# A change to a kernel

A Trainium2 kernel in Tile. Each change is traced through the code before it is run; then its result is given, and at the end why.

## The inputs

From the reference program:

~~~python
D_MODEL = 1024
BATCH = 1
SEQ = 256
DEPTH = 1
D_MIX = D_MODEL
D_CONF = D_MIX // 4
D_ATT = D_MIX // 4
D_SC = D_MIX // 4
D_POOL = D_MIX - D_CONF - D_ATT - D_SC
HEAD_DIM = 64
N_ATT_HEADS = D_ATT // HEAD_DIM
CONF_KERNEL = 31
SC_KERNEL = 3
POOL_WINDOWS = (2, 4, 8, 16)
N_POOL_GROUPS = len(POOL_WINDOWS)
POOL_GROUP_DIM = D_POOL // N_POOL_GROUPS
D_FF = 4 * D_MODEL
D_PLE = 256
Q_BLOCK = 128
EPS = 1e-6
SPLITS = (2 * D_CONF, D_ATT, D_ATT, D_ATT, N_ATT_HEADS, D_SC, D_SC, D_SC, D_POOL)
D_IN = sum(SPLITS)
SPLIT_IDX = tuple(int(s) for s in np.cumsum(SPLITS)[:-1])
DEPTH_2 = 2
N_EVEN = (DEPTH_2 + 1) // 2
N_ODD = DEPTH_2 // 2
ROPE_THETA = 10000.0
MLA_HEADS = 8
MLA_Q_LORA = 384
MLA_KV_LORA = 256
MLA_NOPE = 64
MLA_ROPE = 32
MLA_V = 64
DIFF_HEADS = 4
DIFF_HD = 64
DIFF_V = 2 * DIFF_HD
A_IN = MLA_Q_LORA + MLA_KV_LORA + MLA_ROPE + 2 * DIFF_HEADS * 2 * DIFF_HD + DIFF_HEADS * DIFF_V
A_MIX = MLA_HEADS * MLA_V + DIFF_HEADS * DIFF_V
SSM_HEADS = 8
def setup_inputs(seed=0):
    out = dict(first_inputs(seed))
    for name, value in second_inputs(seed + 1).items():
        if name != "x":
            out[name + "_2"] = value
    return out
def setup_inputs(seed=0):
    import zlib
    import numpy as np
    out = dict(_drawn_inputs(seed))
    spreads = {}
    factors = {'b_forget': 8.0,
     'conf_ln_g': 2.872,
     'conf_ln_b': 7.677,
     'pool_scale': 2.773,
     'g_ple_pre': 5.235,
     'a_q_norm_2': 8.0,
     'a_kv_norm_2': 8.0,
     'a_lq1_2': 5.757,
     'a_lk1_2': 200.0,
     'a_subln_2': 9.11,
     's_conv_b_2': 6.762,
     's_d_2': 200.0,
     's_norm_2': 39.65,
     'h_g_norm_2': 72.714,
     'h_lower_bound_2': 8.0,
     'norm_ffn_2': 5.936,
     'a_lq2_2': 5.433,
     'a_lk2_2': 4.901,
     's_dt_bias_2': 8.0,
     's_a_log_2': 8.0}
    for name, (base, spread) in spreads.items():
        noise = np.random.default_rng([zlib.crc32(name.encode()), seed]).standard_normal(out[name].shape)
        drawn = base * np.exp(spread * noise) if base else spread * noise
        out[name] = jnp.asarray(drawn.astype(out[name].dtype))
    for name, factor in factors.items():
        out[name] = (out[name] * factor).astype(out[name].dtype)
    return out
~~~

## The kernel

This version passes the check below. Parts that the changes do not touch are left out, as marked.

~~~python
from contextlib import ExitStack
import numpy as np
import concourse.bass as bass
import concourse.tile as tile
from concourse import mybir
F32 = mybir.dt.float32
F32R = mybir.dt.float32r
U32 = mybir.dt.uint32
AF = mybir.ActivationFunctionType
ALU = mybir.AluOpType
AX = mybir.AxisListType
P = 128
D = 1024
HD = 512
# ... lines 15 to 26 stand in the diff
def tall(cols, kt, step):
    return [(c, (k, min(k + step, kt))) for c in cols for k in range(0, kt, step)]
def spans(*ends):
# ... lines 30 to 37 stand in the diff
U_ATT = tall(C_ATT, 8, 2)
U_UQ = tall(spans(384, 768), 3, 2)
U_UKV = tall(spans(1024), 2, 1)
# ... lines 41 to 58 left out
class Net:
    def __init__(self, ctx, tc, I, out):
        self.tc, self.nc, self.I, self.out = tc, tc.nc, I, out
        ep = lambda n, b, **k: ctx.enter_context(tc.tile_pool(name=n, bufs=b, **k))
# ... lines 63 to 69 stand in the diff
        for b in range(NB):
# ... lines 71 to 77 stand in the diff
        self.bg = [[], []]
    def late_consts(self):
        nc = self.nc
        self.tri = self.const("tri", [P, P], self.I["c_tri"])
        self.negm = self.const("negm", [P, P], self.I["c_neg"])
        one = self.cst.tile([P, 8], F32, name="one")
        nc.gpsimd.memset(one, 1.0)
        self.ones = one[:, 0:1].to_broadcast([P, P])
        self.mhalf = self.cst.tile([P, 8], F32, name="mhalf")
        nc.gpsimd.memset(self.mhalf, -0.5)
    def const(self, name, shape, src, dt=F32):
# ... lines 89 to 94 left out
    def t(self, tag, shape, dt=F32):
        return self.wk.tile(shape, dt, tag=tag, name=self.name(tag), bufs=self.bufs.get(tag, 1))
    def s(self, n=8, p=P):
        return self.sm.tile([p, n], F32, tag="s", name=self.name("s"))
    def psum(self, tag, shape=(P, 512)):
        return self.ps.tile(list(shape), F32, tag=tag, name=self.name("p" + tag), bufs={"A": 6, "T": 2}[tag])
# ... lines 101 to 105 left out
    def gain(self, name):
        g = self.gp.tile([P, D], F32, tag="g", name=self.name("g"))
        self.nc.sync.dma_start(g, self.I[name].partition_broadcast(P))
        return g
    def pack(self, tag, total, items):
        t = self.t(tag, [P, total])
        o, out = 0, []
        for name, shape, bc in items:
            n = int(np.prod(shape))
            v = t[:, o:o + n]
            o += n
            if name is not None:
                self.nc.sync.dma_start(v, self.I[name].partition_broadcast(P) if bc else self.I[name])
            if len(shape) > 1:
                ax = "abcd"[:len(shape)]
                v = v.rearrange("p (" + " ".join(ax) + ") -> p " + " ".join(ax), **dict(zip(ax, shape)))
            out.append(v)
        assert o <= total, (tag, o, total)
        return out
    def rstd(self, ss, n, N):
        g = self.nc.gpsimd
        m, r = self.s(), self.s()
        g.tensor_scalar(m[:, :n], ss, 1.0 / N, EPS, op0=ALU.mult, op1=ALU.add)
        g.tensor_tensor(r[:, :n], m[:, :n], self.mhalf[:, :n], ALU.pow)
        return r
    def sumsq(self, src, out, scale=1.0):
        j = self.t("t2", [P, src.shape[-1]])
        self.nc.scalar.activation(j, src, AF.Square, scale=scale, accum_out=out)
    def tr4(self, srcs):
        ps = self.psum("T", [P, 4, P])
# ... lines 136 to 142 left out
    def tsplit(self, src, n, hl):
        ps = self.tr4([src[:, i * P:(i + 1) * P] for i in range(n)])
        self.split((hl[0][:, :n, :], hl[1][:, :n, :]), ps[:, :n, :])
# ... lines 146 to 149 left out
    def enter(self, b, h):
        nc = self.nc
# ... lines 152 to 198 stand in the diff
        raw = self.wp.tile([P, SLOT], F32, tag="raw", name=f"raw{i}", bufs=NRAW)
        nc.sync.dma_start(raw[:, :n], src)
        hi = self.wp.tile([P, SLOT], F32R, tag="whi", name=f"whi{i}", bufs=NSPLIT)
# ... lines 202 to 218 left out
    def chunks(self, name, units):
        src = self.I[name]
        o, out = 0, []
        for p in units:
            u = p[-1]
            n = usize(u)
            out.append((src[o:o + P * n].rearrange("(p n) -> p n", p=P), n, p))
            o += P * n
        return out
# ... lines 228 to 291 stand in the diff
    def log1pexp(self, x, n):
        nc = self.nc
        v = nc.vector
        a, u, d, r, z, s2, p, o = (self.s() for _ in range(8))
        v.scalar_tensor_tensor(a[:, :n], x, -1.0, x, op0=ALU.mult, op1=ALU.max)
        nc.scalar.activation(u[:, :n], a[:, :n], AF.Exp, scale=-1.0)
        v.tensor_scalar(d[:, :n], u[:, :n], 2.0, None, op0=ALU.add)
        v.reciprocal(r[:, :n], d[:, :n])
# ... lines 300 to 305 stand in the diff
        v.tensor_tensor(o[:, :n], p[:, :n], z[:, :n], ALU.mult)
        return o
    def soft(self, sc, out, G, scale):
        nc = self.nc
        mx, nm, sm, rs = self.s(), self.s(), self.s(), self.s()
# ... lines 311 to 317 left out
    def keysT(self, S, heads, kb, eng):
        tp = self.tr4([S(h)[:, kb * P:(kb + 1) * P] for h in heads])
# ... lines 320 to 322 left out
    def proj(self, name):
        st = self.st
        def fn(b, pay, w):
            ((c0, c1), (k0, k1)) = pay[0]
            h = c0 // HD
            if k0 == 0:
# ... lines 329 to 335 stand in the diff
        v = nc.vector
        st = self.st
# ... lines 338 to 349 left out
        def conf(b, ps):
# ... lines 351 to 377 left out
            yield
            tp = self.tr4([xn[:, 0:128], xn[:, 128:256]])
# ... lines 380 to 385 stand in the diff
                    nc.tensor.matmul(po[:, m, :], wpw[:, k, m * P:(m + 1) * P], su[:, k, :], start=k == 0, stop=k == 1)
            self.split(self.part(st[b]["ct"][0], 0, 2), po[:, 0:2, :])
        def forget(b, ps):
            c = self.t("t1", [P, 256])
            nc.scalar.activation(c, ps[:, 0:256], AF.Copy, scale=self.R[b])
            st[b]["scc"] = c
# ... lines 392 to 398 stand in the diff
            pc = self.psum("T")
# ... lines 400 to 402 left out
            cq = self.s()
# ... lines 404 to 410 left out
            ckm = self.t("t2", [P, 4, P])
# ... lines 412 to 418 stand in the diff
            q = self.t("t2", [P, 512])
# ... lines 420 to 433 stand in the diff
                w = pss[:, 0:2 * K].rearrange("p (a k) -> p a k", a=2)
                nc.tensor.matmul(w, QT[:, i, :], KTz[:, i, :, 0:K], start=True, stop=True)
                for j in range(2):
                    h = 2 * i + j
                    if b:
                        v.scalar_tensor_tensor(S[:, j, 0:P], w[:, j, 0:P], cq[:, h:h + 1], ck0[:, h, :],
# ... lines 440 to 455 stand in the diff
                for kb in range(b + 1):
                    nc.tensor.matmul(po[o:o + 64, h // 2, :], V[:, kb, h * 64:(h + 1) * 64], PT[kb][:, h, :],
# ... lines 458 to 461 left out
            for g in range(4):
# ... lines 463 to 466 left out
                if b:
# ... lines 468 to 473 stand in the diff
                nc.tensor.matmul(po[o:o + 64, g // 2, :], wpl[o:o + 64, g // 2, :], dT[o:o + 64, g // 2, :],
                                 start=True, stop=True)
            for m in range(2):
                hi, lo = (t[:, 2 + m, :] for t in st[b]["ct"][1])
# ... lines 478 to 480 left out
        def sconv(b, ps):
            tt = self.t("t2", [P, 512])
            v.scalar_tensor_tensor(tt[:, 0:256], ps[:, 0:256], self.R[b], st[b]["scc"], op0=ALU.mult, op1=ALU.mult)
            nc.scalar.activation(tt[:, 256:512], ps[:, 256:512], AF.Copy, scale=self.R[b])
# ... lines 485 to 490 stand in the diff
                v.tensor_scalar(a, cT[:, g, b * P:b * P + P], wsc[:, g, 0:1], None, op0=ALU.mult)
# ... lines 492 to 498 stand in the diff
            (c0, c1), (k0, k1) = pay[0]
# ... lines 500 to 506 left out
            if k1 == 8:
                self.task(b, parts[[c[0] for c in C_IN1].index(c0)](b, ps))
        return fn
# ... lines 510 to 515 stand in the diff
                if k0 == 0:
# ... lines 517 to 528 stand in the diff
                    st[b]["dn", h] = self.psum("A")
                rr = st[b]["r", j]
# ... lines 531 to 537 stand in the diff
        st = self.st
        def fn(b, pay, w):
# ... lines 540 to 560 left out
            if k1 == 8:
                sg = self.t("t2", [P, HD])
# ... lines 563 to 573 stand in the diff
                rr = st[b]["r", j]
                if k0 == 0:
                    st[b]["dn"] = [self.psum("A") for _ in range(2)]
                for h in range(2):
# ... lines 578 to 584 stand in the diff
            ps = st[b]["up"]
# ... lines 586 to 597 stand in the diff
        v = nc.vector
        st = self.st
# ... lines 600 to 602 left out
        DV = self.t("P4b", [P, 2, 512])
        rope, qn, kvn, sub, lv, kpe = self.pack("P6", 1536, [
# ... lines 605 to 642 left out
        def dqk(name):
            def run(b, ps):
                t = self.t("t2", [P, 8, 64])
                rot(t, ps.rearrange("p (n w) -> p n w", n=8), 8, 32, self.R[b], rope[:, b, 64:128], rope[:, b, 128:192])
                yield
                f = t.rearrange("p n w -> p (n w)")
                tp = self.tr4([f[:, i * P:(i + 1) * P] for i in range(4)])
                if name == "q":
                    st[b]["dq"] = self.t("t2", [P, 4, P])
                    nc.scalar.activation(st[b]["dq"], tp, AF.Copy)
# ... lines 653 to 658 stand in the diff
            w = ps[:, 0:G * K].rearrange("p (g k) -> p g k", g=G)
# ... lines 660 to 670 stand in the diff
                                 DKz[:, h, :, 0:K], start=True, stop=True)
# ... lines 672 to 681 stand in the diff
                        nc.tensor.matmul(po[:, i, :], PT[:, 2 * kb + i, :], DV[:, kb, h * P:(h + 1) * P],
                                         start=kb == 0, stop=kb == b)
# ... lines 684 to 701 stand in the diff
            nc.scalar.activation(Q[:, :, 0:64], q[:, :, 0:64], AF.Copy)
            rot(Q[:, :, 64:96], q[:, :, 64:96], 4, 16, 1.0, rope[:, b, 0:32], rope[:, b, 32:64])
            yield
            tp = self.tr4([Q[:, h, :] for h in range(4)])
# ... lines 706 to 708 left out
        def ukv(b, i, ps):
# ... lines 710 to 714 left out
            yield
# ... lines 716 to 721 stand in the diff
            for h0 in range(0, 4, G):
                pss = self.psum("A")
                for h in range(G):
# ... lines 725 to 735 stand in the diff
                for kb in range(b + 1):
# ... lines 737 to 743 stand in the diff
            if name == "in":
                if c0 == 0 and k0 == 0:
                    st[b]["ct"] = [self.xhalf(), self.xhalf()]
                if k0 == 0:
                    st[b]["acc"] = self.psum("A")
                ps = st[b]["acc"][:, :n]
# ... lines 750 to 760 stand in the diff
                if k1 == 3:
# ... lines 762 to 767 stand in the diff
                    self.mm3(st[b]["kv"][h], lambda k: (x[0][:, k, :], x[1][:, k, :]), range(k0, k1), w, 1024, h * HD,
                             h * HD + HD, k0 == 0, k1 == 2)
# ... lines 770 to 772 left out
    def mixer3(self, _):
        nc = self.nc
        v, gp = nc.vector, nc.gpsimd
        st = self.st
# ... lines 777 to 798 left out
        def evict(b, ps):
            t = self.t("t2", [P, 512])
            nc.scalar.activation(t, ps, AF.Copy, scale=self.R[b])
            return [t[:, i * P:(i + 1) * P] for i in range(4)]
        def hf(b, ps):
            t = evict(b, ps)
            yield
# ... lines 806 to 811 stand in the diff
                v.tensor_scalar(T[:, h, :], T[:, h, :], lb[:, 4 + h:5 + h], lb[:, h:h + 1], op0=ALU.mult, op1=ALU.add)
                v.tensor_scalar(k[:, h, :], k[:, h, :], lb[:, 4 + h:5 + h], None, op0=ALU.mult)
# ... lines 814 to 821 stand in the diff
                    nc.tensor.matmul(p[:, h, :], k[:, h, :], q[:, h, :], start=True, stop=True)
                return p
# ... lines 824 to 829 stand in the diff
# ... lines 830 to 834 left out
                t0, t1 = T4[:, :, 0, 0:1], T4[:, :, 1, 0:1]
                v.tensor_tensor(q4[:, :, 1, :], q4[:, :, 1, :], t0.to_broadcast([P, m, n]), ALU.mult)
                gp.tensor_tensor(k4[:, :, 0, :], k4[:, :, 0, :], t1.to_broadcast([P, m, n]), ALU.mult)
# ... lines 838 to 851 stand in the diff
            for h in range(4):
                c = slice(h * P, (h + 1) * P)
# ... lines 854 to 856 left out
            o = self.t("t2", [P, 4, P])
            nc.scalar.activation(o, p, AF.Copy)
# ... lines 859 to 865 stand in the diff
        def hg(b, ps):
# ... lines 867 to 873 stand in the diff
                t = evict(b, ps)
                yield
                tp = self.tr4(t)
                gs = slice(4 * half, 4 * half + 4)
                nc.scalar.activation(XB[:, gs, b, 3:], tp, AF.Copy)
                if b == 0:
                    nc.scalar.activation(XB[:, gs, 1, 0:3], tp[:, :, P - 3:], AF.Copy)
                c = self.t("t2", [P, 4, P])
                for i in range(4):
                    g = 4 * half + i
                    a = c[:, i, :]
# ... lines 885 to 893 stand in the diff
                    nc.scalar.activation(st[b]["xs"], tp.rearrange("p a b -> p (a b)"), AF.Copy)
                    return
                pcb = self.psum("T", [P, 4, P])
                for g in range(2):
                    nc.tensor.matmul(pcb[:, g, :], c[:, g, :], c[:, 2 + g, :], start=True, stop=True)
                st[b]["cbm"] = self.t("t1", [P, 2, P])
                v.tensor_tensor(st[b]["cbm"], pcb[:, 0:2, :], self.tri.unsqueeze(1).to_broadcast([P, 2, P]), ALU.mult)
                if b == 0:
                    gp.tensor_copy(B0, c[:, 0:2, :])
                else:
                    p2 = self.psum("T", [P, 4, P])
                    for g in range(2):
# ... lines 906 to 911 stand in the diff
            nc.scalar.activation(z[:, 0:256], ps[:, 0:256], AF.Silu, scale=self.R[b])
# ... lines 913 to 919 stand in the diff
            gp.memset(ap[:, 8:], 0.0)
            v.tensor_tensor(ap[:, 0:8], dt, ah, ALU.mult)
            p = self.psum("T", [P, 4, P])
# ... lines 923 to 938 stand in the diff
                E = self.t("t2", [P, 4, P])
# ... lines 940 to 943 left out
# ... lines 944 to 949 stand in the diff
# ... lines 950 to 972 left out
        def fin(b, ps):
# ... lines 974 to 990 stand in the diff
            if c0 == 0 and k0 == 0:
                st[b]["ct"] = [self.xhalf(), self.xhalf()]
            if k0 == 0:
                st[b]["acc"] = self.psum("A")
            ps = st[b]["acc"][:, :n]
            self.mm3(ps, self.xof(b), range(k0, k1), w, n, 0, n, k0 == 0, k1 == 8)
# ... lines 997 to 1004 stand in the diff
# ... lines 1005 to 1015 left out
def _chunks(w, units):
    out = []
    for (n0, n1), (k0, k1) in units:
        c = w[k0 * P:k1 * P, n0:n1].reshape(k1 - k0, P, n1 - n0)
        out.append(c.transpose(1, 0, 2).reshape(-1))
    return out
# ... lines 1022 to 1051 left out
def prepare(inp):
    a = {k: np.asarray(v) for k, v in inp.items()}
    o = _consts()
    cat = lambda parts: np.concatenate(parts)
# ... lines 1056 to 1058 left out
    ix = np.r_[0:512, 1796:2052, 1280:1284, 512:1024, 1024:1280, 2052:2308, 1284:1796]
    o["w_in"] = cat(_chunks(w[:, ix], U_IN1))
    o["w_out"] = cat(_chunks(a["w_out"][0], U_SQ))
# ... lines 1062 to 1072 stand in the diff
    for l in range(2):
        o[f"w_ffn2_{l}"] = cat([_chunks(a[names[u[0]]][l], u[2:])[0] for u in ffn2_units()])
# ... lines 1075 to 1091 left out
def kernel(**inputs):
# ... lines 1093 to 1096 left out
    I = {k: nc.dram_tensor(f"in_{k}", v.shape, mybir.dt.from_np(v.dtype), kind="ExternalInput").ap()
# ... lines 1098 to 1103 left out
~~~

## The check

Each version is built for the chip and then run in the instruction-level simulator with its race detector on. The run must end, and the outputs must be finite and agree with the reference within bounds. A version can fail by a data race, a semaphore race, a deadlock, NaN or inf, wrong values, a read of memory that it has not written, or a refusal by the build. The simulator fills memory that was never written with NaN and refuses most reads of bytes that still belong to an earlier tile. Tile gives a tile its slot at its first write; tiles of one tag take their slots in the order in which the code first writes them, while other ready work may be reordered; a deadlock over slots is found when the kernel is built.

## Change 1, to the kernel above

~~~diff
--- before.py
+++ after.py
@@ -15,12 +15,11 @@
 NB = 2
 EPS = 1e-6
 SLOT = 1024
-NSPLIT = 10
+NSPLIT=8
 NRAW = 4
-LAG = 6
-PUMP = 1
+LAG=4
 XBUFS = 6
-T2BUFS = 12
+T2BUFS=19
 T1BUFS = 8
 def usize(u):
     return (u[0][1] - u[0][0]) * (u[1][1] - u[1][0])
@@ -30,8 +29,8 @@
     return list(zip((0,) + ends[:-1], ends))
 C_IN1 = spans(512, 772, 1284, 1796, 2308)
 C_SQ = spans(512, 1024)
-C_ATT = spans(384, 672, 1184, 1696, 2208)
-C_REC = spans(512, 1024, 1536, 2048, 2560, 2824, 3080, 3592)
+C_ATT = spans(288, 672, 1184, 1696, 2208)
+C_REC = spans(264, 776, 1288, 1800, 2312, 2824, 3080, 3592)
 U_IN1 = tall(C_IN1, 8, 2)
 U_SQ = tall(C_SQ, 8, 2)
 U_PP = tall(spans(1024), 2, 1)
@@ -63,7 +62,7 @@
         self.cst, self.wp, self.hp = ep("cst", 1), ep("wp", 1), ep("hp", 1)
         self.xp, self.gp, self.wk, self.sm = ep("xp", XBUFS), ep("gp", 2), ep("wk", 1), ep("sm", 48)
         self.ps = ep("ps", 1, space=bass.MemoryType.PSUM)
-        self.bufs = {"t2": T2BUFS, "t1": T1BUFS}
+        self.bufs = {"t2": T2BUFS, "t1": T1BUFS, "PT": 2}
         self.n = 0
         nc = self.nc
         self.H = [self.hp.tile([P, D], F32, name=f"H{b}") for b in range(NB)]
@@ -71,7 +70,7 @@
             for h in range(2):
                 c = slice(h * HD, (h + 1) * HD)
                 nc.sync.dma_start(self.H[b][:, c], I["x"][b * P:(b + 1) * P, c])
-        self.g_in = self.gain(LAYERS[0][1])
+        self.g_first = self.gain(LAYERS[0][1])
         self.ident = self.const("ident", [P, P], I["c_ident"])
         self.X = [[None, None], [None, None]]
         self.R, self.SS, self.Q = [None, None], [None, None], [None, None]
@@ -152,47 +151,49 @@
         c = slice(h * HD, (h + 1) * HD)
         if h == 0:
             self.SS[b] = self.s()
-        if self.last:
-            self.sumsq(self.H[b][:, c], self.SS[b][:, h:h + 1])
-        else:
+        li = self.li[b] + 1
+        g = self.gi[li]
+        last = li == self.total_layers
+        if not last:
             xg = self.t("t2", [P, HD])
-            nc.vector.tensor_tensor(xg, self.H[b][:, c], self.g_in[:, c], ALU.mult)
+            nc.vector.tensor_tensor(xg, self.H[b][:, c], g[:, c], ALU.mult)
+            yield
             self.X[b][h] = self.xhalf()
             self.tsplit(xg, 4, self.X[b][h])
-            self.sumsq(self.H[b][:, c], self.SS[b][:, h:h + 1])
+        self.sumsq(self.H[b][:, c], self.SS[b][:, h:h + 1])
         if h == 1:
             ss = self.SS[b]
             nc.gpsimd.tensor_tensor(ss[:, 2:3], ss[:, 0:1], ss[:, 1:2], ALU.add)
             self.R[b] = self.rstd(ss[:, 2:3], 1, D)[:, 0:1]
-            if self.last:
+            if last:
                 for i in range(2):
                     k = slice(i * HD, (i + 1) * HD)
                     y = self.t("t2", [P, HD])
-                    nc.vector.scalar_tensor_tensor(y, self.H[b][:, k], self.R[b], self.g_in[:, k],
-                                                   op0=ALU.mult, op1=ALU.mult)
+                    nc.vector.scalar_tensor_tensor(y, self.H[b][:, k], self.R[b], g[:, k], op0=ALU.mult, op1=ALU.mult)
                     nc.sync.dma_start(self.out[b * P:(b + 1) * P, k], y)
+            yield
     def residual(self, b, h, src):
-        with self.tc.high_priority():
-            c = slice(h * HD, (h + 1) * HD)
-            self.nc.vector.tensor_tensor(self.H[b][:, c], src, self.H[b][:, c], ALU.add)
-            self.enter(b, h)
+        c = slice(h * HD, (h + 1) * HD)
+        self.nc.vector.tensor_tensor(self.H[b][:, c], src, self.H[b][:, c], ALU.add)
+        yield from self.enter(b, h)
     def postnorm(self, b, h, src):
         nc = self.nc
-        with self.tc.high_priority():
-            if h == 0:
-                self.Q[b] = self.s(), src
-            ss, s0 = self.Q[b]
-            self.sumsq(src, ss[:, h:h + 1])
-            if h == 0:
-                return
-            nc.gpsimd.tensor_tensor(ss[:, 2:3], ss[:, 0:1], ss[:, 1:2], ALU.add)
-            r = self.rstd(ss[:, 2:3], 1, D)
-            for i, p in enumerate((s0, src)):
-                c = slice(i * HD, (i + 1) * HD)
-                y = self.t("t2", [P, HD])
-                nc.vector.scalar_tensor_tensor(y, p, r[:, 0:1], self.g_out[:, c], op0=ALU.mult, op1=ALU.mult)
-                nc.vector.tensor_tensor(self.H[b][:, c], self.H[b][:, c], y, ALU.add)
-                self.enter(b, i)
+        if h == 0:
+            self.Q[b] = self.s(), src
+        ss, s0 = self.Q[b]
+        self.sumsq(src, ss[:, h:h + 1])
+        if h == 0:
+            return
+        nc.gpsimd.tensor_tensor(ss[:, 2:3], ss[:, 0:1], ss[:, 1:2], ALU.add)
+        r = self.rstd(ss[:, 2:3], 1, D)
+        g = self.go[self.li[b]]
+        yield
+        for i, p in enumerate((s0, src)):
+            c = slice(i * HD, (i + 1) * HD)
+            y = self.t("t2", [P, HD])
+            nc.vector.scalar_tensor_tensor(y, p, r[:, 0:1], g[:, c], op0=ALU.mult, op1=ALU.mult)
+            nc.vector.tensor_tensor(self.H[b][:, c], self.H[b][:, c], y, ALU.add)
+            yield from self.enter(b, i)
     def load(self, i):
         nc = self.nc
         src, n = self.units[i][1:3]
@@ -228,64 +229,70 @@
     def task(self, b, gen):
         if next(gen, self) is not self:
             self.bg[b].append(gen)
-    def pump(self, b, n):
-        q = self.bg[b]
-        while q and n > 0:
-            if next(q[0], self) is self:
-                q.pop(0)
-            else:
-                n -= 1
+    def pump(self, b):
+        self.bg[b] = [g for g in self.bg[b] if next(g, self) is not self]
     def build(self, phases=99):
         layers = LAYERS[:phases]
-        self.units, ranges = [], []
+        self.units, self.bound = [], set()
         for li, (meth, pre, post, name, units, pool) in enumerate(layers):
-            a = len(self.units)
+            self.bound.add(len(self.units))
             for k, (src, n, pay) in enumerate(self.chunks(name, units)):
                 self.units.append((li, src, n, pay, bool(pool) and k % pool == pool - 1))
-            ranges.append((a, len(self.units)))
-        self.w, self.st = {}, [dict(), dict()]
-        ld, pos = 0, [0, 0]
-        self.last = False
-        def loads(k=0):
+        self.w, self.st, self.made = {}, [dict(), dict()], {}
+        self.gi, self.go = {0: self.g_first}, {}
+        total = len(self.units)
+        pos, freed, ld = [0, 0], 0, 0
+        lay = [-1, -1]
+        def loads(upto):
             nonlocal ld
-            while ld < len(self.units) and ld < min(pos[1] + NSPLIT, 10 ** 9 if k == 0 else k):
+            while ld < min(total, upto):
                 self.load(ld)
                 ld += 1
+        def blocked(b):
+            return pos[b] in self.bound and bool(self.bg[b])
         def step(b):
-            loads()
             i = pos[b]
-            li, src, n, pay = self.units[i][:4]
-            fns[b](b, pay, self.w[i])
+            li = self.units[i][0]
+            if lay[b] != li:
+                lay[b] = li
+                keep = self.st[b].get("ct")
+                self.st[b].clear()
+                self.st[b]["ct"] = keep
+                if b == 0:
+                    self.ahead(layers, li)
+            self.li[b] = li
+            self.made[li](b, self.units[i][3], self.w[i])
             pos[b] += 1
-            self.pump(b, PUMP)
-            self.pump(1 - b, PUMP)
         loads(3)
-        with self.tc.high_priority():
-            self.late_consts()
+        self.late_consts()
+        self.li = [-1, -1]
+        self.total_layers = len(layers)
+        for b in range(NB):
+            for h in range(2):
+                for _ in self.enter(b, h):
+                    pass
+        self.setup(layers, 0)
+        while pos[1] < total:
+            loads(freed + NSPLIT)
+            freed = pos[1]
+            can0 = pos[0] < min(total, ld) and not blocked(0)
+            can1 = pos[1] < pos[0] and not blocked(1)
+            if can1 and (pos[0] - pos[1] >= LAG or not can0):
+                step(1)
+            elif can0:
+                step(0)
             for b in range(NB):
-                for h in range(2):
-                    self.enter(b, h)
-        self.made = {}
-        fns = [None, None]
-        self.setup(layers, 0)
-        for li, (meth, pre, post, name, units, pool) in enumerate(layers):
-            a, z = ranges[li]
-            self.last = li + 1 >= len(layers)
-            self.g_out = self.gain(post) if post else None
-            nxt = layers[li + 1][1] if not self.last else "norm_final_2"
-            if nxt:
-                self.g_in = self.gain(nxt)
-            fns = [self.made[li]] * 2
-            for i in range(a, z):
-                step(0)
-                if i == a + 1:
-                    self.setup(layers, li + 1)
-                if i - LAG >= a:
-                    step(1)
-            self.pump(0, 10 ** 9)
-            while pos[1] < z:
-                step(1)
-            self.pump(1, 10 ** 9)
+                self.pump(b)
+        while self.bg[0] or self.bg[1]:
+            for b in range(NB):
+                self.pump(b)
+    def ahead(self, layers, li):
+        if layers[li][2]:
+            self.go[li] = self.gain(layers[li][2])
+        nxt = layers[li + 1][1] if li + 1 < len(layers) else "norm_final_2"
+        if nxt:
+            self.gi[li + 1] = self.gain(nxt)
+        self.setup(layers, li + 1)
     def setup(self, layers, li):
         if li < len(layers):
             self.made[li] = getattr(self, layers[li][0])(*layers[li][3:4])
@@ -300,6 +307,7 @@
         v.tensor_tensor(z[:, :n], u[:, :n], r[:, :n], ALU.mult)
         v.tensor_tensor(s2[:, :n], z[:, :n], z[:, :n], ALU.mult)
         v.tensor_scalar(p[:, :n], s2[:, :n], 1.0 / 17, None, op0=ALU.mult)
+        yield
         for k in (15, 13, 11, 9, 7, 5, 3):
             v.scalar_tensor_tensor(p[:, :n], p[:, :n], 1.0 / k, s2[:, :n], op0=ALU.add, op1=ALU.mult)
         v.tensor_scalar(p[:, :n], p[:, :n], 2.0, 2.0, op0=ALU.mult, op1=ALU.add)
@@ -329,7 +337,7 @@
                 st[b]["o"] = self.psum("A")
             self.mm3(st[b]["o"], self.xof(b, st[b]["ct"]), range(k0, k1), w, HD, 0, HD, k0 == 0, k1 == 8)
             if k1 == 8:
-                (self.postnorm if self.g_out is not None else self.residual)(b, h, st[b]["o"])
+                self.task(b, (self.postnorm if self.li[b] in self.go else self.residual)(b, h, st[b]["o"]))
         return fn
     def mixer1(self, _):
         nc = self.nc
@@ -380,6 +388,7 @@
             su = self.t("t1", [P, 2, P])
             for g in range(2):
                 nc.scalar.activation(su[:, g, :], tp[:, g, :], AF.Silu, scale=lng[:, g:g + 1], bias=lnb[:, g:g + 1])
+            yield
             po = self.psum("T", [P, 4, P])
             for m in range(2):
                 for k in range(2):
@@ -392,7 +401,7 @@
             f = self.s()
             v.scalar_tensor_tensor(f[:, 0:4], ps[:, 256:260], self.R[b], bfg, op0=ALU.mult, op1=ALU.add)
             yield
-            l = self.log1pexp(f[:, 0:4], 4)
+            l = yield from self.log1pexp(f[:, 0:4], 4)
             lf = lf0 if b == 0 else self.s()
             v.scalar_tensor_tensor(lf[:, 0:4], f[:, 0:4], 0.0, l[:, 0:4], op0=ALU.min, op1=ALU.subtract)
             yield
@@ -412,7 +421,8 @@
             v.tensor_tensor(ckm, pk, self.negm.unsqueeze(1).to_broadcast([P, 4, P]), ALU.subtract)
             if b == 0:
                 nc.scalar.activation(ck0, pk, AF.Copy)
-            st[b]["cq"], st[b]["ckm"] = cq, ckm
+            st[b]["cq", b], st[b]["ckm"] = cq, ckm
+            yield
         def qk(b, ps):
             r8 = self.s()
             nc.gpsimd.tensor_scalar(r8[:, 0:1], self.R[b], 0.125, None, op0=ALU.mult)
@@ -420,14 +430,17 @@
             nc.scalar.activation(q[:, 0:256], ps[:, 0:256], AF.Copy, scale=r8[:, 0:1])
             nc.scalar.activation(q[:, 256:512], ps[:, 256:512], AF.Copy, scale=self.R[b])
             yield
+            while ("cq", b) not in st[b]:
+                yield
             tp = self.tr4([q[:, i * P:(i + 1) * P] for i in range(4)])
             QT = self.t("t1", [P, 2, P])
             nc.scalar.activation(QT, tp[:, 0:2, :], AF.Copy)
             v.tensor_copy(KTz[0:64, :, 0, b * P:(b + 1) * P], tp[0:64, 2:4, :])
             v.tensor_copy(KTz[64:128, :, 1, b * P:(b + 1) * P], tp[64:128, 2:4, :])
             K = (b + 1) * P
-            cq, ckm = st[b]["cq"], st[b]["ckm"]
-            st[b]["S"] = []
+            cq, ckm = st[b]["cq", b], st[b]["ckm"]
+            yield
+            SS = []
             for i in range(2):
                 pss = self.psum("A")
                 S = self.t("t2", [P, 2, K])
@@ -440,16 +453,22 @@
                                                op0=ALU.add, op1=ALU.subtract)
                     v.scalar_tensor_tensor(S[:, j, b * P:K], w[:, j, b * P:K], cq[:, h:h + 1], ckm[:, h, :],
                                            op0=ALU.add, op1=ALU.subtract)
+                yield
                 rs = self.soft(S, S, 2, 1.0)
                 for j in range(2):
                     v.tensor_scalar(S[:, j, :], S[:, j, :], rs[:, j:j + 1], None, op0=ALU.mult)
-                st[b]["S"].append(S)
-                yield
+                SS.append(S)
+                yield
+            st[b]["S"] = SS
         def vpool(b, ps):
             nc.scalar.activation(V[:, b, :], ps, AF.Copy, scale=self.R[b])
             yield
+            while "S" not in st[b]:
+                yield
+            yield
             S = st[b]["S"]
             PT = [self.keysT(lambda h: S[h // 2][:, h % 2, :], range(4), kb, "av"[kb]) for kb in range(b + 1)]
+            yield
             po = self.psum("T", [P, 4, P])
             for h in range(4):
                 o = (h % 2) * 64
@@ -468,6 +487,7 @@
                     nc.tensor.matmul(dst, V[:, 0, vs], band[:, 2, g, :], start=False, stop=True)
             dT = self.t("t1", [P, 2, P])
             nc.scalar.activation(dT, pd[:, 0:2, :], AF.Copy)
+            yield
             po = self.psum("T", [P, 4, P])
             for g in range(4):
                 o = (g % 2) * 64
@@ -485,6 +505,8 @@
             yield
             tp = self.tr4([tt[:, i * P:(i + 1) * P] for i in range(4)])
             nc.scalar.activation(cT[:, :, 2 + b * P:2 + (b + 1) * P], tp[:, 0:2, :], AF.Copy)
+            bT = self.t("t1", [P, 2, P])
+            nc.scalar.activation(bT, tp[:, 2:4, :], AF.Copy)
             acc = self.t("t1", [P, 2, P])
             for g in range(2):
                 a = acc[:, g, :]
@@ -492,7 +514,8 @@
                 for j in range(1, 3):
                     v.scalar_tensor_tensor(a, cT[:, g, b * P + j:b * P + j + P], wsc[:, g, j:j + 1], a,
                                            op0=ALU.mult, op1=ALU.add)
-            v.tensor_tensor(acc, tp[:, 2:4, :], acc, ALU.mult)
+            yield
+            v.tensor_tensor(acc, bT, acc, ALU.mult)
             self.split(self.part(st[b]["ct"][1], 0, 2), acc)
         parts = (conf, forget, qk, vpool, sconv)
         def fn(b, pay, w):
@@ -510,6 +533,14 @@
     def ffn1(self, _):
         nc = self.nc
         st = self.st
+        def act(b, j, ps):
+            y = self.t("t2", [P, HD])
+            nc.scalar.activation(y, ps, AF.Relu, scale=self.R[b])
+            nc.scalar.activation(y, y, AF.Square)
+            yield
+            rr = self.t("t2", [P, 4, P], F32R), self.t("t2", [P, 4, P], F32R)
+            self.tsplit(y, 4, rr)
+            st[b]["r", j] = rr
         def fn(b, pay, w):
             kind, j, ((c0, c1), (k0, k1)) = pay
             if kind == "up":
@@ -517,12 +548,7 @@
                     st[b]["up"] = self.psum("A")
                 self.mm3(st[b]["up"], self.xof(b), range(k0, k1), w, HD, 0, HD, k0 == 0, k1 == 8)
                 if k1 == 8:
-                    y = self.t("t2", [P, HD])
-                    nc.scalar.activation(y, st[b]["up"], AF.Relu, scale=self.R[b])
-                    nc.scalar.activation(y, y, AF.Square)
-                    rr = self.t("t2", [P, 4, P], F32R), self.t("t2", [P, 4, P], F32R)
-                    self.tsplit(y, 4, rr)
-                    st[b]["r", j] = rr
+                    self.task(b, act(b, j, st[b]["up"]))
             else:
                 h = c0 // HD
                 if k0 == 0:
@@ -531,7 +557,7 @@
                 self.mm3(st[b]["dn", h], lambda k: (rr[0][:, k - 4 * j, :], rr[1][:, k - 4 * j, :]), range(k0, k1), w,
                          HD, 0, HD, k0 == 0, k1 == 32)
                 if k1 == 32:
-                    self.postnorm(b, h, st[b]["dn", h])
+                    self.task(b, self.postnorm(b, h, st[b]["dn", h]))
         return fn
     def ple(self, _):
         nc = self.nc
@@ -563,11 +589,19 @@
                 nc.scalar.activation(sg, st[b]["acc"], AF.Sigmoid, scale=self.R[b])
                 h = c0 // HD
                 nc.vector.tensor_tensor(sg, st[b]["pp"][h], sg, ALU.mult)
-                self.postnorm(b, h, sg)
+                self.task(b, self.postnorm(b, h, sg))
         return fn
     def ffn2(self, _):
         nc = self.nc
         st = self.st
+        def act(b, j, ps):
+            y = self.t("t2", [P, HD])
+            nc.scalar.activation(y[:, 0:256], ps[:, 0, :], AF.Silu, scale=self.R[b])
+            nc.vector.scalar_tensor_tensor(y[:, 256:512], ps[:, 1, :], self.R[b], y[:, 0:256], op0=ALU.mult, op1=ALU.mult)
+            yield
+            rr = self.t("t1", [P, 2, P], F32R), self.t("t1", [P, 2, P], F32R)
+            self.tsplit(y[:, 256:512], 2, rr)
+            st[b]["r", j] = rr
         def fn(b, pay, w):
             kind, j, ((c0, c1), (k0, k1)) = pay
             if kind == "dn":
@@ -578,7 +612,7 @@
                     self.mm3(st[b]["dn"][h], lambda k: (rr[0][:, k - 2 * j, :], rr[1][:, k - 2 * j, :]), range(k0, k1), w,
                              1024, h * HD, h * HD + HD, k0 == 0, k1 == 22)
                     if k1 == 22:
-                        self.residual(b, h, st[b]["dn"][h])
+                        self.task(b, self.residual(b, h, st[b]["dn"][h]))
                 return
             if kind == "gate" and k0 == 0:
                 st[b]["up"] = self.psum("A", [P, 2, 256])
@@ -586,12 +620,7 @@
             self.mm3(ps[:, int(kind == "up"), :], self.xof(b), range(k0, k1), w, 256, 0, 256, k0 == 0, k1 == 8)
             if kind == "gate" or k1 < 8:
                 return
-            y = self.t("t2", [P, HD])
-            nc.scalar.activation(y[:, 0:256], ps[:, 0, :], AF.Silu, scale=self.R[b])
-            nc.vector.scalar_tensor_tensor(y[:, 256:512], ps[:, 1, :], self.R[b], y[:, 0:256], op0=ALU.mult, op1=ALU.mult)
-            rr = self.t("t1", [P, 2, P], F32R), self.t("t1", [P, 2, P], F32R)
-            self.tsplit(y[:, 256:512], 2, rr)
-            st[b]["r", j] = rr
+            self.task(b, act(b, j, ps))
         return fn
     def mixer2(self, _):
         nc = self.nc
@@ -653,6 +682,7 @@
                 else:
                     v.tensor_copy(DKz[0:64, :, 0, b * P:(b + 1) * P], tp[0:64, :, :])
                     nc.scalar.activation(DKz[64:128, :, 1, b * P:(b + 1) * P], tp[64:128, :, :], AF.Copy)
+                    st[b]["dk"] = 1
             return run
         def probs(b, ps, G, scale):
             K = (b + 1) * P
@@ -660,11 +690,12 @@
             v.tensor_tensor(w[:, :, b * P:K], w[:, :, b * P:K], self.negm.unsqueeze(1).to_broadcast([P, G, P]), ALU.add)
             S = self.t("t2", [P, G, K])
             return S, self.soft(w, S, G, scale)
-        def diff(b, ps):
-            nc.scalar.activation(DV[:, b, :], ps, AF.Copy, scale=self.R[b])
+        def dsc(b):
+            while "dq" not in st[b] or "dk" not in st[b]:
+                yield
             yield
             K = (b + 1) * P
-            od = self.t("t2", [P, 4, P])
+            st[b]["ds"] = []
             for h in range(4):
                 pss = self.psum("A")
                 nc.tensor.matmul(pss[:, 0:2 * K].rearrange("p (g k) -> p g k", g=2), st[b]["dq"][:, h, :],
@@ -672,10 +703,22 @@
                 S, rs = probs(b, pss, 2, 64 ** -0.5)
                 r2 = self.s()
                 nc.gpsimd.tensor_tensor(r2[:, 0:1], rs[:, 1:2], lam[:, 1:2], ALU.mult)
-                PT = self.t("t2", [P, 4, P])
+                yield
+                yield
+                PT = self.t("PT", [P, 4, P])
                 tp = self.tr4([S[:, i, kb * P:(kb + 1) * P] for kb in range(b + 1) for i in range(2)])
                 m = 2 * (b + 1)
                 self.copy("av"[h % 2], PT[:, :m, :], tp[:, :m, :])
+                st[b]["ds"].append((PT, rs, r2))
+                yield
+        def diff(b, ps):
+            nc.scalar.activation(DV[:, b, :], ps, AF.Copy, scale=self.R[b])
+            yield
+            od = self.t("t2", [P, 4, P])
+            for h in range(4):
+                while len(st[b]["ds"]) <= h:
+                    yield
+                PT, rs, r2 = st[b]["ds"][h]
                 po = self.psum("T", [P, 4, P])
                 for i in range(2):
                     for kb in range(b + 1):
@@ -684,18 +727,22 @@
                 t = self.t("t1", [P, P])
                 nc.scalar.activation(t, po[:, 1, :], AF.Copy, scale=r2[:, 0:1])
                 v.scalar_tensor_tensor(od[:, h, :], po[:, 0, :], rs[:, 0:1], t, op0=ALU.mult, op1=ALU.add)
-                yield
+                if h % 2:
+                    yield
             ss = self.s()
             for h in range(4):
                 self.sumsq(od[:, h, :], ss[:, h:h + 1])
             r = self.rstd(ss[:, 0:4], 4, P)
+            yield
             for h in range(4):
                 v.scalar_tensor_tensor(od[:, h, :], od[:, h, :], r[:, h:h + 1], sub, op0=ALU.mult, op1=ALU.mult)
+            yield
             yield
             tp = self.tr4([od[:, h, :] for h in range(4)])
             hi, lo = st[b]["ct"][1]
             nc.scalar.activation(hi, tp, AF.Copy, scale=0.8)
             v.scalar_tensor_tensor(lo, tp, 0.8, hi.bitcast(F32), op0=ALU.mult, op1=ALU.subtract)
+            yield
         def uq(b, i, ps):
             q = ps.rearrange("p (h e) -> p h e", e=96)
             Q = self.t("t2", [P, 4, 96])
@@ -716,6 +763,9 @@
             tp = self.tr4([Kt[:, h, :] for h in range(4)])
             self.copy("av"[i], KT[:, 4 * i:4 * i + 4, b * P:(b + 1) * P], tp[0:96])
             yield
+            while ("q", i) not in st[b]:
+                yield
+            yield
             K = (b + 1) * P
             G = 4 // (b + 1)
             S = []
@@ -725,11 +775,14 @@
                     nc.tensor.matmul(pss[:, h * K:(h + 1) * K], st[b]["q", i][:, h0 + h, :], KT[:, 4 * i + h0 + h, 0:K],
                                      start=True, stop=True)
                 s, rs = probs(b, pss, G, 96 ** -0.5)
+                yield
                 for h in range(G):
                     v.tensor_scalar(s[:, h, :], s[:, h, :], rs[:, h:h + 1], None, op0=ALU.mult)
                     S.append(s[:, h, :])
                 yield
+            yield
             PT = [self.keysT(lambda h: S[h], range(4), kb, "av"[kb]) for kb in range(b + 1)]
+            yield
             po = self.psum("T", [P, 4, P])
             for h in range(4):
                 o = (h % 2) * 64
@@ -737,7 +790,7 @@
                     nc.tensor.matmul(po[o:o + 64, h // 2, :], V[:, kb, 4 * i + h, :], PT[kb][:, h, :],
                                      start=kb == 0, stop=kb == b)
             self.split(self.part(st[b]["ct"][0], 2 * i, 2 * i + 2), po[:, 0:2, :])
-        parts = (cqn, ckvn, dqk("q"), dqk("k"), diff)
+        parts = (ckvn, cqn, dqk("k"), dqk("q"), diff)
         def fn(b, pay, w):
             name, i, ((c0, c1), (k0, k1)) = pay
             n = c1 - c0
@@ -750,11 +803,13 @@
                 self.mm3(ps, self.xof(b), range(k0, k1), w, n, 0, n, k0 == 0, k1 == 8)
                 if k1 == 8:
                     self.task(b, parts[i](b, ps))
+                    if i == 3:
+                        self.task(b, dsc(b))
             elif name == "uq":
                 if k0 == 0:
                     st[b]["acc"] = self.psum("A")
                     while "cq" not in st[b]:
-                        self.pump(b, 1)
+                        self.pump(b)
                 ps = st[b]["acc"][:, :n]
                 x = st[b]["cq"]
                 self.mm3(ps, lambda k: (x[0][:, k, :], x[1][:, k, :]), range(k0, k1), w, n, 0, n, k0 == 0, k1 == 3)
@@ -762,6 +817,8 @@
                     self.task(b, uq(b, i, ps))
             else:
                 if k0 == 0:
+                    while "ckv" not in st[b]:
+                        self.pump(b)
                     st[b]["kv"] = [self.psum("A") for _ in range(2)]
                 x = st[b]["ckv"]
                 for h in range(2):
@@ -806,6 +863,7 @@
             q, k, T, sT = self.pack("P8b", 2048, [(None, (4, P), 0)] * 4)
             st[b]["hg"] = q, k, T, sT
             tp = self.tr4(t)
+            st[b]["f"] = 1
             nc.scalar.activation(T, tp, AF.Sigmoid)
             nc.scalar.activation(k, tp, AF.Sigmoid, scale=-1.0)
             for h in range(4):
@@ -814,8 +872,11 @@
         def hq(b, ps):
             t = evict(b, ps)
             yield
+            while "f" not in st[b]:
+                yield
             q, k, T, sT = st[b]["hg"]
             nc.scalar.activation(q, self.tr4(t), AF.Silu)
+            yield
             def scores(k):
                 p = self.psum("A", [P, 4, P])
                 for h in range(4):
@@ -824,6 +885,7 @@
             p = scores(k)
             v.tensor_tensor(sT, p, self.ident.unsqueeze(1).to_broadcast([P, 4, P]), ALU.mult)
             v.tensor_tensor(q, q, T, ALU.mult)
+            yield
             flat = lambda a: a.rearrange("p h t -> p (h t)")
             for i in range(7):
                 n = 1 << i
@@ -838,14 +900,19 @@
                 if i < 6:
                     gp.tensor_tensor(t0, t0, t1, ALU.mult)
                 yield
+                yield
             if b == 0:
                 gp.tensor_copy(K0, k)
             else:
                 p = scores(K0)
                 st[b]["sO"] = self.t("t2", [P, 4, P])
                 nc.scalar.activation(st[b]["sO"], p, AF.Copy)
+            st[b]["lv"] = 1
         def hi(b, ps):
             nc.scalar.activation(V[:, b, :], ps, AF.Copy, scale=self.R[b])
+            yield
+            while "lv" not in st[b]:
+                yield
             yield
             sT = st[b]["hg"][3]
             p = self.psum("T", [P, 4, P])
@@ -859,7 +926,9 @@
             ss = self.s()
             for h in range(4):
                 self.sumsq(o[:, h, :], ss[:, h:h + 1])
+            yield
             r = self.rstd(ss[:, 0:4], 4, P)
+            yield
             for h in range(4):
                 v.scalar_tensor_tensor(o[:, h, :], o[:, h, :], r[:, h:h + 1], hgn, op0=ALU.mult, op1=ALU.mult)
             st[b]["o4"] = o
@@ -867,7 +936,10 @@
             g = self.t("t2", [P, 512])
             nc.scalar.activation(g, ps, AF.Silu, scale=self.R[b])
             yield
+            while "o4" not in st[b]:
+                yield
             v.tensor_tensor(g, g, st[b]["o4"].rearrange("p a b -> p (a b)"), ALU.mult)
+            yield
             self.tsplit(g, 4, st[b]["ct"][1])
         def conv(half):
             def run(b, ps):
@@ -885,9 +957,9 @@
                     v.tensor_scalar(a, XB[:, g, b, 0:P], cw[:, g, 0:1], cb[:, g:g + 1], op0=ALU.mult, op1=ALU.add)
                     for j in range(1, 4):
                         v.scalar_tensor_tensor(a, XB[:, g, b, j:j + P], cw[:, g, j:j + 1], a, op0=ALU.mult, op1=ALU.add)
-                    if i % 2:
-                        yield
+                    yield
                 nc.scalar.activation(c, c, AF.Silu)
+                yield
                 if half == 0:
                     tp = self.tr4([c[:, i, :] for i in range(4)])
                     st[b]["xs"] = self.t("t2", [P, 512])
@@ -906,6 +978,7 @@
                         nc.tensor.matmul(p2[:, g, :], B0[:, g, :], c[:, 2 + g, :], start=True, stop=True)
                     st[b]["cbo"] = self.t("t1", [P, 2, P])
                     nc.scalar.activation(st[b]["cbo"], p2[:, 0:2, :], AF.Copy)
+                st[b]["cbd"] = 1
             return run
         def ssd(b, ps):
             z = st[b]["z"] = self.t("t2", [P, 512])
@@ -913,7 +986,7 @@
             xd, dt = self.s(), self.s()
             v.scalar_tensor_tensor(xd, ps[:, 256:264], self.R[b], dtb, op0=ALU.mult, op1=ALU.add)
             yield
-            l = self.log1pexp(xd, 8)
+            l = yield from self.log1pexp(xd, 8)
             v.scalar_tensor_tensor(dt, xd, 0.0, l, op0=ALU.max, op1=ALU.add)
             yield
             ap = self.t("t1", [P, P])
@@ -923,16 +996,21 @@
             nc.tensor.matmul(p[:, 0, :], ap, self.tri, start=True, stop=True)
             AT = self.t("t1", [P, P])
             nc.scalar.activation(AT, p[:, 0, :], AF.Copy)
+            yield
             p2 = self.psum("T", [P, 4, P])
             nc.tensor.transpose(p2[:, 0, :], AT, self.ident)
             Aq = self.s()
             v.tensor_copy(Aq, p2[:, 0, 0:8])
+            while "xs" not in st[b]:
+                yield
             xs = st[b]["xs"].rearrange("p (h e) -> p h e", e=64)
             xh = self.t("t2", [P, 8, 64])
             gp.tensor_tensor(xh, xs, dt.unsqueeze(2).to_broadcast([P, 8, 64]), ALU.mult)
             xf = xh.rearrange("p h e -> p (h e)")
             y = self.t("t2", [P, 8, 64])
             gp.tensor_tensor(y, xs, dsk.unsqueeze(2).to_broadcast([P, 8, 64]), ALU.mult)
+            while "cbd" not in st[b]:
+                yield
             dc = self.s()
             for g in range(2):
                 pb = self.psum("A", [P, 4, P])
@@ -944,6 +1022,7 @@
                 if b == 0:
                     v.tensor_tensor(dc[:, 4 * g:4 * g + 4], pb[:, :, P - 1], Aq[:, 4 * g:4 * g + 4], ALU.subtract)
                 nc.scalar.activation(E, E, AF.Exp)
+                yield
                 v.tensor_tensor(E, E, st[b]["cbm"][:, g, :].unsqueeze(1).to_broadcast([P, 4, P]), ALU.mult)
                 yield
                 py = self.psum("A", [P, 2, 2, P])
@@ -974,17 +1053,24 @@
             z = st[b]["z"]
             nc.scalar.activation(z[:, 256:512], ps, AF.Silu, scale=self.R[b])
             yield
+            while "y" not in st[b]:
+                yield
+            yield
             y = st[b]["y"]
             gp.tensor_tensor(y, y, z, ALU.mult)
+            yield
             ss = self.s()
             for g in range(2):
                 self.sumsq(y[:, g * 256:(g + 1) * 256], ss[:, g:g + 1])
             r = self.rstd(ss[:, 0:2], 2, 256)
+            yield
             for g in range(2):
                 c = slice(g * 256, (g + 1) * 256)
                 v.scalar_tensor_tensor(y[:, c], y[:, c], r[:, g:g + 1], snm[:, c], op0=ALU.mult, op1=ALU.mult)
+            yield
             self.tsplit(y, 4, st[b]["ct"][0])
-        parts = (hf, hq, hi, conv(0), conv(1), ssd, fin, hg)
+            yield
+        parts = (ssd, hf, hq, conv(0), conv(1), hi, fin, hg)
         def fn(b, pay, w):
             (c0, c1), (k0, k1) = pay[0]
             n = c1 - c0
@@ -997,8 +1083,8 @@
             if k1 == 8:
                 self.task(b, parts[[c[0] for c in C_REC].index(c0)](b, ps))
         return fn
-W_ATT = [("in", i, u) for i, c in enumerate(C_ATT) for u in tall([c], 8, 2)]
-W_ATT += [("uq", u[0][0] // 384, u) for u in U_UQ] + [("ukv", 0, u) for u in U_UKV]
+W_ATT = [[("in", i, u) for u in tall([c], 8, 2)] for i, c in enumerate(C_ATT)]
+W_ATT = sum(W_ATT[:3], []) + [("ukv", 0, u) for u in U_UKV] + [("uq", u[0][0] // 384, u) for u in U_UQ] + sum(W_ATT[3:], [])
 W_PLE = [("proj", u) for u in U_PP] + [("gate", u) for u in U_SQ]
 one = lambda us: [(u,) for u in us]
 LAYERS = [
@@ -1062,11 +1148,12 @@
     f = [_chunks(a["w_up" if u[0] == "up" else "w_down"][0], u[2:])[0] for u in ffn1_units()]
     o["w_ffn1"] = cat(f)
     o["w_ple"] = cat(_chunks(a["w_ple_proj"][0], U_PP) + _chunks(a["w_ple_gate"][0], U_SQ))
-    o["w_attn"] = cat(_chunks(a["a_w_in_2"][0], U_ATT) + _chunks(a["a_w_uq_2"][0], U_UQ)
-                      + _chunks(a["a_w_ukv_2"][0], U_UKV))
+    ix = np.r_[384:672, 0:384, 1184:1696, 672:1184, 1696:2208]
+    m = {"in": a["a_w_in_2"][0][:, ix], "uq": a["a_w_uq_2"][0], "ukv": a["a_w_ukv_2"][0]}
+    o["w_attn"] = cat([_chunks(m[u[0]], u[2:])[0] for u in W_ATT])
     o["w_attn_out"] = cat(_chunks(a["a_w_out_2"][0], U_SQ))
     w = a["s_w_in_2"][0]
-    ix = np.r_[2056:2568, 1544:2056, 2568:3080, 512:1024, 1024:1536, 0:256, 1536:1544, 256:512, 3080:3592]
+    ix = np.r_[0:256, 1536:1544, 2056:2568, 1544:2056, 512:1024, 1024:1536, 2568:3080, 256:512, 3080:3592]
     o["w_rec"] = cat(_chunks(w[:, ix], U_REC))
     o["w_rec_out"] = cat(_chunks(a["s_w_out_2"][0], U_SQ))
     names = {"gate": "ffn_gate_2", "up": "ffn_up_2", "dn": "ffn_down_2"}
~~~

### Trace

1. Hunks in order.
 - Constants: NSPLIT 10 to 8, LAG 6 to 4, PUMP gone, T2BUFS 12 to 19. `C_ATT` and `C_REC` are reordered.
 - `self.bufs` gains "PT": 2. `g_in` becomes `g_first`, with dictionaries `gi` and `go`.
 - `enter`, `residual` and `postnorm` become generators. High priority is dropped.
 - `pump` advances every pending generator once. `build` steps the two row blocks with one loop, and `ahead` sets up layer li+1.
 - `log1pexp` yields. In mixer1, extra yields, waits on `cq` and `S`, and a new tile `bT` (t1).
 - `ffn1`, `ffn2`: `act` is deferred by one yield.
 - mixer2: a new generator `dsc` puts PT tiles in tag "PT"; ckv and k columns come first, and ukv/uq precede the last two "in" columns.
 - mixer3: flags `f`, `lv`, `cbd`; parts become `(ssd, hf, hq, conv(0), conv(1), hi, fin, hg)`.
 - `prepare`: new column permutations.

2. Do the permutations match the parts? Attention: `np.r_[384:672, 0:384, 1184:1696, 672:1184, 1696:2208]` has widths 288, 384, 512, 512, 512, which are the spans 288, 672, 1184, 1696, 2208. The parts are ckvn, cqn, k, q, diff. Recurrent: 256+8=264, then 512 five times, 256, 512, giving 264, 776, 1288, 1800, 2312, 2824, 3080, 3592. Both agree. Weights are laid out over the same `W_ATT` list that the kernel walks.

3. Weight slots. `loads(freed + NSPLIT)` loads unit i only when i-8 < `freed`, a previous value of `pos[1]`. Block 1 has then issued its last matmuls on unit i-8. Closed.

4. Gains, two slots. When block 0 enters layer li, `go[li]` and `gi[li+1]` are requested while block 1 may still need `go[li-1]` and `gi[li]`. With block 1's last unit at iteration t, its generator reads the old gains at t and t+1. Block 0 is then about four units into layer li, so its own postnorm comes later in the code. The new DMA waits for readers that do not depend on it.

5. `act` in ffn1 and ffn2: does `rr = st[b]["r", j]` find its key? The task runs to its yield within the step, and the pump that ends the same iteration writes `st[b]["r", j]`. Block b's next step is a later iteration, so the key exists.

6. "PT" with two slots: does the third copy strand a PSUM tile? Let block 0 end the q column at iteration 1. `dsc` then makes PT at 4, 7, 10 and 13. Block 0's steps fall on 3, 5, 7, 9; `diff` starts at 9 and, in that pump, consumes the first two PTs. The third, at 10, comes after those readers. Block 0 is then blocked at the layer's end, so block 1 steps every iteration: its q column ends at 8, its PTs fall at 11, 14, 17 and 20, and its `diff` starts at 13. The live count stays within two in code order. Closed.

7. Space: NSPLIT drops two slots of each split tile, at 1024 F32 = 4096 B. That frees 16384 B if both halves use that count. T2 adds 7 × 2048 = 14336 B and PT adds 2 × 2048 = 4096 B. The growth is about 2 KiB, and the total cannot be formed from the printed lines.

8. mixer3 tiles per row block. `hf` does `q, k, T, sT = self.pack("P8b", 2048, [(None, (4, P), 0)] * 4)`. `pack` calls `self.t(tag, ...)`, which takes `bufs=self.bufs.get(tag, 1)`. The dictionary holds only t2, t1 and PT, so "P8b" has one slot, and each block's `hf` asks for its own tile of it. Its first writes in `hf` are `nc.scalar.activation(T, tp, AF.Sigmoid)` and the one for k.

 When is block 0's tile released? After its last reader. `sT` is a view of it, fetched in `hi` as `sT = st[b]["hg"][3]` beside `p = self.psum("T", [P, 4, P])`. The matmul lines are partly omitted, but the fetched `sT` has no evident use other than this product. So block 1's P8b waits for block 0's `hi`, which needs a "T" slot.

9. "T" has two slots: `bufs={"A": 6, "T": 2}`. Now the order by hand. Units of mixer3, four to each of these columns: ssd 0-3, hf 4-7, hq 8-11, conv0 12-15, conv1 16-19, hi 20-23. Block 1 executes unit j when block 0 has just done unit j+3.
 - Block 1's `hf`, unit 7: block 0 is near 10 or 11. In the next pump `tp = self.tr4(t)` writes a T slot (slot A). Its readers write into block 1's P8b, which is not available.
 - Block 1's `hq`, unit 11: block 0 is near 14 or 15. `while "f" not in st[b]` passes, because `f` is set by code order straight after the transpose. `nc.scalar.activation(q, self.tr4(t), AF.Silu)` transposes into a T slot (slot B), and its reader also writes P8b.
 - Block 0's `hi` is created after unit 23 and writes its `p` later still.

 In T's first-write order, block 1's two transposes therefore stand before block 0's `hi`.

10. Could something break this? Between the two transposes, block 0's other T tiles can pass through slot B, so they do not hold it permanently. Once block 1's `hq` transpose takes B, both slots await P8b. P8b awaits block 0's `hi` matmul; that awaits a T slot. Block 0's conv1 transposes queue too. Reordering ready work does not help, because tiles of one tag get their first writes in code order and none of these becomes ready. The Trainium skill's PSUM page says TensorE's only output is PSUM, so the transposes and `hi`'s product need PSUM tiles, here those of tag "T".

11. Did the old order have this cycle? There `hi` was the third part, units 8-11, with LAG 6. Block 1's `hf` ended when block 0 was near unit 9, and its `hq` ended at unit 7 with block 0 near 13. Block 0's `hi` thus came before block 1's `hq` transpose, and slot B stayed usable. Moving `hi` behind conv0 and conv1 places it twelve units after hq, and a lag of four cannot cover that.

12. Remaining places: `log1pexp` with `yield from` returns its tile properly. `bT` is written before the yield. K0, B0 and cT are written by block 0 about seven iterations before block 1 reads them. `st[b].clear()` runs only once that block's generators are empty, because of `blocked`.

13. Weighing: the numeric paths, gains and weight slots close. The P8b and T cycle follows from program order, independent of timing, and would be met when the schedule is built. Forecast: a slot deadlock in mixer3. The remaining doubt is in the omitted matmul lines of `hi`.

Verdict before the run: it deadlocks (chance of passing: 8 in 100).

### Result

The version deadlocked.

~~~text
DeadlockException: Deadlock detected!
Tile P8b_896_6879 (needed by I-6885, InstActivation from kernel.py::867) is waiting for a slot of tag 'P8b' of pool 'wk' (bufs=1); all of that tag's slots are held by P8b_886_6772.
Tile whi222_7121 (needed by I-7123, InstActivation from kernel.py::204) is waiting for a slot of tag 'whi' of pool 'wp' (bufs=8); all of that tag's slots are held by whi214_6831, whi215_6849, whi216_6867, whi217_6911, whi218_6950, whi219_6980, whi220_7010, whi221_7069.
Tile pT_910_7048 (needed by I-7049, InstMatmult from kernel.py::137) is waiting for a slot of tag 'T' of pool 'ps' (bufs=2); all of that tag's slots are held by pT_897_6880, pT_907_7022.
Tile raw226_7328 (needed by I-7329, InstDMACopy from kernel.py::201) is waiting for a slot of tag 'raw' of pool 'wp' (bufs=4); all of that tag's slots are held by raw222_7119, raw223_7166, raw224_7218, raw225_7280.
If the tiles on a line above must be live at the same time, raise bufs= for their tag or give some of them another tag.
  line 1187, in kernel: with tile.TileContext(nc) as tc, ExitStack() as ctx:
~~~

## Trying a fix

Steps 8 to 10 found it. P8b_896_6879 waits behind P8b_886_6772, block 1 behind block 0; pT_897_6880 and likely pT_907_7022 are block 1's transposes holding both T slots, so pT_910_7048 waits. Block 1's `hf` must follow block 0's `hi` product in code, which needs no space.

~~~diff
--- before.py
+++ after.py
@@ -861,4 +861,6 @@
             t = evict(b, ps)
             yield
+            while b and "sTread" not in st[0]:
+                yield
             q, k, T, sT = self.pack("P8b", 2048, [(None, (4, P), 0)] * 4)
             st[b]["hg"] = q, k, T, sT
@@ -924,4 +926,5 @@
             o = self.t("t2", [P, 4, P])
             nc.scalar.activation(o, p, AF.Copy)
+            st[b]["sTread"] = 1
             ss = self.s()
             for h in range(4):
~~~

Block 1's P8b tile and both its transposes now follow block 0's last printed use of `sT`. The flag cannot be missed: `blocked` keeps block 0 in the layer until `hi` ends, and block 1 is pumped after block 0 in that iteration. Moving `hi` alone would not suffice, since `lv` takes about seventeen pumps. Two evicted t2 tiles live longer, by count within nineteen. Left-out lines, and faults the deadlock hid in the later layers, remain the risk. Chance of passing: 72 in 100.

The patched version passed the check.

The pass confirms that the printed wait breaks the cycle for the check; the patched version was not run on a chip. It cures the fault and keeps the new part order, but gives up block 1's early transposes beside block 0's chain. The try's "must follow" is too strong: a second "P8b" slot would also part the tiles, if space allows. The reading of pT_907_7022 and "last printed use" rest on left-out lines. That moving `hi` alone fails was not run.

## Why change 1 failed

The rule, from the check's account of Tile: a tag's slots go out at first write, in code order. A one-slot tile may be asked for early as long as the work that waits for it does not hold every slot that the holder's last use, or work ahead of that use in the same tag, still needs, and none of its own first writes stands ahead of theirs in the code order of a tag.

Before the change, `hi` came third, a lag of six kept block 1 back, and `hq` had one yield per level where it now has two. Block 0's product therefore came before block 1's second transpose.

On a chip. The build stops while the instructions are being ordered, so no program exists and nothing reaches a chip.

The trace in hindsight. The forecast was right, and steps 8 to 10 decided it. Step 8 rested on left-out lines for `hi`'s product, and step 12 on partly omitted code; the result fits the reading in step 8. The waiting "T" tile likely belongs to block 0's conv(0), an earlier member of the queue that step 10 describes. The backlog on "whi" and "raw", likely weight units not yet consumed, was not foreseen. Step 11 names the new place of `hi` and the lag. By hand count the yields added to `hq` do not delay `hi` in the new order, since block 0's `lv` is set before its `hi` column ends. The patched version showed no second fault.

To carry over. When work is reordered between two interleaved blocks, check for each scarce tag that the last reader of its holder does not come after work of the other block that fills every slot of a second tag which that reader needs, and that can release those slots only by writing the first tag.
